# A change to a kernel

A Trainium2 kernel in raw Bass. Each change is traced through the code before it is run; then its result is given, and at the end why.

## The inputs

From the reference program:

~~~python
D_MODEL = 1024
BATCH = 1
SEQ = 512
DEPTH = 2
GLA_HEADS = 4
GLA_DK = 64
GLA_DV = 128
GLA_GATE_RANK = 16
GLA_GATE_TEMP = 16.0
GLA_CHUNK = 64
NSA_HEADS = 8
NSA_KV_GROUPS = 2
NSA_HPG = NSA_HEADS // NSA_KV_GROUPS
NSA_DH = 64
NSA_CMP_BLOCK = 32
NSA_CMP_STRIDE = 16
NSA_CMP_HIDDEN = 128
NSA_SEL_BLOCK = 64
NSA_TOPN = 16
NSA_WINDOW = 512
NSA_QBLOCK = 128
NSA_BRANCHES = 3
SGU_WIDTH = 2 * D_MODEL
SGU_GROUPS = 8
SGU_CHUNK = 128
FFN_HIDDEN = 4 * D_MODEL
NORM_EPS = 1e-6
NEG_BIG = -1e30
POS_BIG = 1e30
EVEN_PROJ_SIZES = (GLA_HEADS * GLA_DK, GLA_HEADS * GLA_DK, GLA_HEADS * GLA_DV, GLA_GATE_RANK, GLA_HEADS * GLA_DV, NSA_HEADS * NSA_DH, NSA_KV_GROUPS * NSA_DH, NSA_KV_GROUPS * NSA_DH, NSA_KV_GROUPS * NSA_DH, NSA_KV_GROUPS * NSA_DH, NSA_KV_GROUPS * NSA_DH, NSA_KV_GROUPS * NSA_DH, NSA_HEADS * NSA_BRANCHES)
EVEN_PROJ_WIDTH = sum(EVEN_PROJ_SIZES)
EVEN_MIX_WIDTH = GLA_HEADS * GLA_DV + NSA_HEADS * NSA_DH
DEPTH_2 = 1
GRID_W = 64
HEAD_DIM = 64
def setup_inputs(seed=0):
    out = dict(first_inputs(seed))
    for name, value in second_inputs(seed + 1).items():
        if name != "x":
            out[name + "_2"] = value
    return out
def setup_inputs(seed=0):
    import zlib
    import numpy as np
    out = dict(_drawn_inputs(seed))
    spreads = {}
    factors = {'nsa_gate_b': 4.689,
     'o_ln_g': 3.8,
     'o_ln_b': 22.564,
     'ln0_b_2': 2.8,
     'b_in_2': 8.0,
     'na_rpb_2': 42.814,
     'swa_sink_2': 64.0,
     'b_out_2': 3.355,
     'ln1_b_2': 2.782,
     'b_ff1_2': 6.871,
     'b_ff2_2': 3.332,
     'ln2_b_2': 2.795}
    for name, (base, spread) in spreads.items():
        noise = np.random.default_rng([zlib.crc32(name.encode()), seed]).standard_normal(out[name].shape)
        drawn = base * np.exp(spread * noise) if base else spread * noise
        out[name] = jnp.asarray(drawn.astype(out[name].dtype))
    for name, factor in factors.items():
        out[name] = (out[name] * factor).astype(out[name].dtype)
    return out
~~~

## The kernel

This version passes the check below. Parts that the changes do not touch are left out, as marked.

~~~python
from contextlib import ExitStack
import numpy as np
import concourse.bass as bass
from concourse import mybir
F32 = mybir.dt.float32
F32R = mybir.dt.float32r
BF16 = mybir.dt.bfloat16
ACT = mybir.ActivationFunctionType
ALU = mybir.AluOpType
AX = mybir.AxisListType
P = 128
T = 512
HT = T // 2
TB = T // P
D = 1024
KC = D // P
# ... lines 17 to 20 left out
HD = 64
# ... lines 22 to 31 left out
BASE, NP = {}, 0
# ... lines 33 to 35 left out
VEC, NV = {}, 0
# ... lines 37 to 39 left out
    VEC[_name] = NV
    NV += _n
CON, NC = {}, 0
# ... lines 43 to 63 left out
        _lo, _hi = max(0, _t - 1) * P, min(TB, _t + 2) * P
        PAIRS.append(("swa", _p, _t, _lo, _hi - _lo))
NU = len(PAIRS)
LAST_OF = {}
for _i, _u in enumerate(PAIRS):
# ... lines 69 to 74 stand in the diff
            i = n - first
            if name.startswith("ffn"):
                return "act" if i % 16 < 8 else "dve"
            if name == "sgu_in":
                return "gelu" if i < 16 else "dve"
# ... lines 80 to 83 left out
READS = {"act": [0], "dve": [0]}
for _n in range(NP):
    _r = panel_reader(_n)
    for _e in READS:
        READS[_e].append(READS[_e][-1] + (_r == _e))
NA_PAIRS = U_SWA - U_NA
BESIDE = set(range(BASE["mix2_in"] + 12, BASE["mix2_branch"]))
QUAD = (2, 3, 4, 5)
LED = ("ffn0", "ffn1", "mix2_in", "ffn2")
TAIL_AT = {"ffn0": 4, "sgu_out": 6, "ffn1": 7, "mix2_out": 9, "ffn2": 11}
NSA_FIRST, NSA_THEN = (7, 6, 4, 5), (2, 3, 0, 1)
BANK = []
# ... lines 96 to 130 left out
def build(nc, stream, x, vec, con, rope, cmp_pos, cmp_w1, cmp_w2, gate_w, w_s, b_s, rpb, mask, out, stop=None):
    with ExitStack() as ctx:
        sems = {}
        def sem(name):
            if name not in sems:
                sems[name] = ctx.enter_context(nc.semaphore(name))
            return sems[name]
# ... lines 138 to 153 left out
        spare = keep("spare", [P, T])
        rs = keep("rs", [P, T])
# ... lines 156 to 158 left out
        vecs = keep("vecs", [P, NV])
# ... lines 160 to 163 left out
        stat = keep("stat", [P, 16, 16])
# ... lines 165 to 167 left out
        def at(name, shape, kb, dt=F32):
            assert shared + int(kb * 1024) + int(np.prod(shape[1:])) * 4 <= nc.sbuf_usable_end, name
            return nc.alloc_sbuf_tensor_at(name, shape, dt, offset=shared + int(kb * 1024))
        xb = at("xb", [P, KC, 2, T], 0, F32R)
        acc = at("acc", [P, KC, T], 32)
# ... lines 173 to 178 stand in the diff
        g_v = at("g_v", [P, TB, T], 32)
        g_s = at("g_s", [P, 2 * TB, 2, P], 40)
        g_q = at("g_q", [P, 2, T], 48)
        g_k = at("g_k", [P, 2, T], 52)
# ... lines 183 to 228 left out
        ps = [ctx.enter_context(nc.psum_tensor(f"ps{i}", [P, T], F32)) for i in range(8)]
        ident = cons[:, CON["ident"]:CON["ident"] + P]
        mean_w = cons[:, CON["mean"]:CON["mean"] + P]
        def col(table, i=0):
            return vecs[:, VEC[table] + i:VEC[table] + i + 1]
        def con_col(name):
            return cons[:, CON[name]:CON[name] + 1]
# ... lines 236 to 238 left out
        taken = {"act": sem("act_taken"), "dve": sem("dve_taken")}
        setup = sem("setup")
        def act_split(act, n, more=0, panels_more=0):
# ... lines 242 to 247 left out
            nc.scalar.activation(ring[:, m % RING, 0], raw[:, m % RING], ACT.Copy).then_inc(hi_done, 1)
        def dve_split(dve, n, more=0):
# ... lines 250 to 253 left out
            nc.vector.tensor_tensor(ring[:, m % RING, 1], raw[:, m % RING], ring[:, m % RING, 0].bitcast(F32),
                                    ALU.subtract).then_inc(lo_done, 1)
        def pe_free_bank(pe, bank, n, more=0):
            before = [m for m in range(max(0, n - 64), n) if bank in BANKS[m]]
            if before and panel_reader(before[-1]) != "gelu":
                r = panel_reader(before[-1])
                pe.wait_ge(taken[r], READS[r][before[-1] + 1] + more)
# ... lines 261 to 263 left out
        def pe_panel(pe, n, operand, ready=None, more=0, free_more=0, blocks=range(KC), bank=None, free=True,
# ... lines 265 to 268 left out
            bank = ps[BANK[n]] if bank is None else bank
            blocks = list(blocks)
            for i, k in enumerate(blocks):
                if ready is not None:
                    pe.wait_ge(ready[0], ready[1] + k + 1)
# ... lines 274 to 286 left out
        def act_item(act, i, dst, src):
            act.wait_ge(sem("xf_ready"), i + 1)
            nc.scalar.activation(dst[:, 0], src, ACT.Copy).then_inc(sem("xhi_ready"), 1)
        def pool_item(pool, i, dst, src):
            pool.wait_ge(sem("xhi_ready"), i + 1)
            nc.gpsimd.tensor_tensor(dst[:, 1], src, dst[:, 0].bitcast(F32), ALU.subtract).then_inc(sem("xlo_ready"), 1)
# ... lines 293 to 297 left out
        def half(s):
            return slice(HT * s, HT * s + HT)
        def act_square(act, i, k, src):
            if 8 * i + k >= 2:
                act.wait_ge(sem("sq_summed"), 8 * i + k - 1)
            nc.scalar.activation(sq[:, k % 2], src, ACT.Square).then_inc(sem("sq_ready"), 1)
        def pool_squares(pool, i):
            for k in range(1, KC - 1):
                pool.wait_ge(sem("sq_ready"), 8 * i + k + 1)
                pool.wait_ge(sem("sq_summed"), 8 * i + (k if k > 1 else 0))
                nc.gpsimd.tensor_tensor(part[:, :], sq[:, 0] if k == 1 else part[:, :], sq[:, k % 2], ALU.add)\
                    .then_inc(sem("sq_summed"), 2 if k == 1 else 1)
        def pe_squares(pe, i):
            pe.wait_ge(sem("sq_summed"), 8 * i + 7)
            nc.tensor.matmul(ps[7][:, :], mean_w, part[:, :], start=True, stop=False)
            pe.wait_ge(sem("sq_ready"), 8 * i + 8)
            nc.tensor.matmul(ps[7][:, :], mean_w, sq[:, 1], start=False, stop=True).then_inc(sem("sq_summed"), 1)
        STEPS = ([("rs", 0), ("step", 0), ("out", 0), ("step", 1), ("split", 0), ("step", 2), ("out", 1), ("step", 3),
                  ("out", 2), ("out", 3), ("split", 1), ("step", 4), ("step", 5), ("split", 2), ("step", 6), ("split", 3),
                  ("step", 7), ("last", 0)],
                 [("rs", 1)] + [("step", k) for k in range(7)] + [("split", 4), ("step", 7), ("last", 1), ("split", 5),
# ... lines 319 to 325 stand in the diff
                    n, bank = n0 + q, q // 2 + (0 if s else 4)
                    if s == 0:
# ... lines 328 to 334 stand in the diff
                                                  stop=(k == KC - 1 and w == 1))
                    if s == 1:
                        mm.then_inc(panel_done, 1)
                    elif q % 2 == 1:
                        mm.then_inc(sem("tail_a"), 1)
                    after(s, q)
        def pe_hold(pe, bank, count):
            for _ in range(count):
                nc.tensor.matmul(bank[:, :], ident, cons[:, CON["scan"]:CON["scan"] + HT], start=True, stop=True)
        HOLD = {"ffn0": (0, 3), "ffn1": (0, 3), "mix2_in": (7, 9), "ffn2": (3, 3)}
        def pe_quad(pe, name, ready, after):
            n0 = BASE[name]
            for s in range(2):
                for k in range(KC):
                    if s == 0 and k % 2 == 0:
                        pe.wait_ge(lo_done, n0 + k // 2 + 1)
                    if k == 0:
                        if s == 0:
                            pe_free(pe, n0 + 1)
                        pe_hold(pe, ps[QUAD[1]][:, half(s)], HOLD[name][s])
                    pe.wait_ge(*ready(s, k))
                    for c in range(4):
                        if s == 0 and k == 0:
                            pe_free(pe, n0 + c)
# ... lines 359 to 373 left out
        def tail_out(eng, name, s, p):
            n0, t0 = tail_base(name)
            if s == 0:
                eng.wait_ge(sem("tail_out"), t0 + p + 1)
            else:
                eng.wait_ge(taken["dve"], READS["dve"][n0 + 2 * p + 2])
        def dve_tail(dve, name, s, p, dst):
            n0, t0 = tail_base(name)
            if s == 0:
                dve.wait_ge(sem("tail_a"), t0 + p + 1)
            else:
                dve.wait_ge(panel_done, n0 + 2 * p + 2)
            src = ps[p if s else 4 + p][:, :].rearrange("p (c t) -> p c t", c=2)
            two = dst[:, 4 + 2 * p:6 + 2 * p, half(s)]
            ins = nc.vector.tensor_tensor(two, two, src, ALU.add)
            if s == 0:
                ins.then_inc(sem("tail_out"), 1)
            else:
                ins.then_inc(taken["dve"], 2)
        def act_post_full(act, r, k):
            nc.scalar.activation(xf[:, k], acc[:, k], ACT.Square).then_inc(sem("post_sq"), 1)
        def act_post_square(act, r, name, s, p):
# ... lines 396 to 398 left out
            nc.scalar.activation(xf[:, 2 * p:2 * p + 2, half(s)], acc[:, 4 + 2 * p:6 + 2 * p, half(s)], ACT.Square)\
                .then_inc(sem("post_sq"), 1)
        def pool_post_full(pool, r):
            pool.wait_ge(sem("base_ready"), 1 if r == 1 else 2)
            for k in range(4):
                pool.wait_ge(sem("post_sq"), 8 * r + k + 1)
                if k > 0:
                    pool.wait_ge(sem("post_part"), POST_PART[r] + k)
                nc.gpsimd.tensor_tensor(part[:, :], part[:, :], xf[:, k], ALU.add).then_inc(sem("post_part"), 1)
        def pool_post_half(pool, r, s, q):
            pool.wait_ge(sem("post_sq"), 8 * r + 4 + 2 * s + q // 2 + 1)
# ... lines 410 to 412 left out
        def pe_post(pe, r, s):
            if r == 0:
                pe.wait_ge(sem("post_part"), 5 * s + 5)
                nc.tensor.matmul(ps[6 + s][:, half(s)], mean_w, part[:, half(s)], start=True, stop=False)
                pe.wait_ge(sem("post_sq"), 4 * s + 4)
                nc.tensor.matmul(ps[6 + s][:, half(s)], mean_w, xf[:, 3, 0:HT], start=False, stop=False)
                mm = nc.tensor.matmul(ps[6 + s][:, half(s)], mean_w, xf[:, 3, HT:T], start=False, stop=True)
            else:
                pe.wait_ge(sem("post_part"), POST_PART[r] + (5 + s + 1 if r == 2 else 4 + 3 * s + 3))
                nc.tensor.matmul(ps[6 + s][:, half(s)], mean_w, part[:, half(s)], start=True, stop=False)
                pe.wait_ge(sem("post_sq"), 8 * r + (6 + s + 1 if r == 2 else 4 + 2 * s + 2))
                mm = nc.tensor.matmul(ps[6 + s][:, half(s)], mean_w, xf[:, 3, half(s)], start=False, stop=True)
            mm.then_inc(sem("post_summed"), 1)
        def act_post_sd(act, r, s):
            act.wait_ge(sem("post_summed"), 2 * r + s + 1)
            nc.scalar.activation(ps[6 + s][:, half(s)], ps[6 + s][:, half(s)], ACT.Sqrt,
                                 bias=con_col("eps6") if r in (0, 2) else 0.0).then_inc(sem("post_sd"), 1)
        def dve_post_rs(dve, chain, r, s):
            dve.wait_ge(sem("post_sd"), 2 * r + s + 1)
            chain(nc.vector.reciprocal(ps[6 + s][:, half(s)], ps[6 + s][:, half(s)]))
        def dve_post_scale(dve, r, s, k, g):
            nc.vector.scalar_tensor_tensor(out=acc[:, k, half(s)], in0=acc[:, k, half(s)], scalar=col("norm_g", g * KC + k),
                                           in1=ps[6 + s][:, half(s)], op0=ALU.mult, op1=ALU.mult).then_inc(sem("post_ready"), 1)
        def dve_post_add(dve, r, s, k):
            dve.wait_ge(sem("post_ready"), 16 * r + 8 * s + k + 1)
            nc.vector.tensor_tensor(h[:, k, half(s)], h[:, k, half(s)], acc[:, k, half(s)], ALU.add)\
                .then_inc(sem("h_ready"), 1)
# ... lines 440 to 464 left out
        def act_boundary(act, r, name, g_pre, square):
            def hi(s, k):
                act.wait_ge(sem("h_ready"), 16 * r + 8 * s + k + 1)
# ... lines 468 to 497 left out
        def pre_ready(name):
            return lambda s, k: (sem("pre_lo"), PRE_AT[name] + 8 * s + k + 1)
        def dve_pre_lo(dve, g, k):
            dve.wait_ge(sem("pre_hi"), k + 1)
            nc.vector.scalar_tensor_tensor(out=xa[:, k, 1], in0=h[:, k], scalar=col("norm_g", g * KC + k),
                                           in1=xa[:, k, 0].bitcast(F32), op0=ALU.mult, op1=ALU.subtract)\
# ... lines 504 to 508 left out
        def pe_pair(pe, n, ready):
# ... lines 510 to 512 left out
            for k in range(KC):
                pe.wait_ge(ready[0], ready[1] + k + 1)
# ... lines 515 to 529 left out
        def pool_mean_full(pool, m, src, ready):
            for k in range(1, 4):
                pool.wait_ge(*ready(k))
                if k > 1:
                    pool.wait_ge(sem("mean_part"), MEAN_PART[m] + k - 1)
                nc.gpsimd.tensor_tensor(part[:, :], src[:, 0] if k == 1 else part[:, :], src[:, k], ALU.add)\
                    .then_inc(sem("mean_part"), 1)
        def pe_mean(pe, m, s, src, ready):
            if m > 0:
                pe.wait_ge(sem("mean_part"), MEAN_PART[m] + 3)
                nc.tensor.matmul(ps[2 - 2 * s][:, half(s)], mean_w, part[:, half(s)], start=True, stop=False)
            for k in range(0 if m == 0 else 4, KC):
                pe.wait_ge(*ready(k))
                mm = nc.tensor.matmul(ps[2 - 2 * s][:, half(s)], mean_w, src[:, k, half(s)], start=(m == 0 and k == 0),
                                      stop=k == KC - 1)
            mm.then_inc(sem("mean_summed"), 1)
        def dve_centre(dve, m, s, k, src):
            if k == 0:
# ... lines 548 to 566 stand in the diff
            chain(nc.vector.reciprocal(ps[6 + s][:, half(s)], ps[6 + s][:, half(s)]))
        def dve_norm(dve, m, s, k, g):
            nc.vector.scalar_tensor_tensor(out=h[:, k, half(s)], in0=h[:, k, half(s)], scalar=col(g, k), in1=ps[6 + s][:, half(s)],
                                           op0=ALU.mult, op1=ALU.mult).then_inc(sem("normed"), 1)
        def act_ln_out(act, m, s, k, b):
            act.wait_ge(sem("normed"), 16 * m + 8 * s + k + 1)
            nc.scalar.activation(xa[:, k, 0, half(s)], h[:, k, half(s)], ACT.Identity, bias=col(b, k))\
                .then_inc(sem("ln_hi"), 1)
            act.wait_ge(sem("ln_hi"), 16 * m + 8 * s + k + 1)
            nc.scalar.activation(h[:, k, half(s)], h[:, k, half(s)], ACT.Identity, bias=col(b, k)).then_inc(sem("ln_h"), 1)
        def pool_ln_lo(pool, m, s, k):
            pool.wait_ge(sem("ln_h"), 16 * m + 8 * s + k + 1)
            nc.gpsimd.tensor_tensor(xa[:, k, 1, half(s)], h[:, k, half(s)], xa[:, k, 0, half(s)].bitcast(F32),
                                    ALU.subtract).then_inc(sem("ln_lo"), 1)
# ... lines 581 to 587 stand in the diff
            for j in range(4, 2 * KC):
                pe_panel(pe, base + j, xa if j < KC else xb, (sem("ff_lo"), u0) if j == KC else None)
            def turn(g):
                for j in range(2 * KC):
                    n = base + j
                    if j < 4:
                        pe.wait_ge(taken["dve"], READS["dve"][base] + KC * (g - 1) + 4 + j + 1)
                    else:
                        r = panel_reader(n - 4)
                        pe.wait_ge(taken[r], READS[r][n - 3] + KC * g)
                    pe_panel(pe, n, xa if j < KC else xb,
                             (sem("ff_lo"), u0 + KC * g) if j == KC else None, more=2 * KC * g, free=False,
                             bank=ps[j % 4])
            with pe.Fori(1, 3) as g:
                turn(g)
# ... lines 603 to 610 stand in the diff
            def panel(g, j):
                if j >= 1 and j <= KC:
                    act.wait_ge(sem("ff_sq"), u0 + j + KC * g)
                    nc.scalar.activation(xb[:, j - 1, 0], ffsq[:, (j - 1) % 2], ACT.Copy).then_inc(sem("ff_hi"), 1)
                if j < KC:
# ... lines 616 to 619 left out
                    b = 0.0 if bias is None else vecs[:, bass.ds(VEC[bias] + j + KC * g, 1)]
                    at = QUAD[j] if g is first and j < 4 else j % 4
                    nc.scalar.activation(relu[:, j % 2], ps[at][:, :], ACT.Relu, bias=b).then_inc(taken["act"], 1)
            first = 0
            for j in range(2 * KC):
# ... lines 625 to 627 left out
                if s == "ffn2" and j < KC:
                    nc.scalar.activation(acc[:, j], h[:, j], ACT.Identity, scale=ALPHA, bias=col("b_ff2", j))\
                        .then_inc(sem("acc_begun"), 1)
                if squares is not None and j >= KC:
                    act_square(act, squares, j - KC, h[:, j - KC])
# ... lines 633 to 636 left out
            for j in range(2 * KC - 4):
                act_split(act, base + 6 * KC + j)
                if squares is not None and j == 2:
                    act.wait_ge(sem("sq_summed"), 8 * squares + KC)
                    nc.scalar.activation(part[:, :], ps[7][:, :], ACT.Square, scale=ROOT8, bias=con_col("eps8"))\
                        .then_inc(sem("base_ready"), 1)
# ... lines 643 to 648 left out
        def post_full(act, s, r, k):
            n = tail_base(s)[0] - 4 + k
            act.wait_ge(taken["dve"], READS["dve"][n + 1])
            act_post_full(act, r, k)
        def dve_ffn(dve, s):
            base = BASE[s]
            u0 = 4 * KC * FFNS.index(s)
            def square(g, j):
                dve.wait_ge(taken["act"], READS["act"][base] + j + 1 + KC * g)
# ... lines 658 to 660 left out
                nc.vector.tensor_tensor(xb[:, j, 1], ffsq[:, j % 2], xb[:, j, 0].bitcast(F32),
                                        ALU.subtract).then_inc(sem("ff_lo"), 1)
            def gather(g, j):
# ... lines 664 to 668 left out
                else:
                    if g is first:
                        dve.wait_ge(sem("acc_begun"), k + 1)
                    else:
                        dve.wait_ge(taken["dve"], READS["dve"][base] + k + 1 + KC * (g - 1))
                    ins = nc.vector.tensor_tensor(acc[:, k], acc[:, k], src, ALU.add)
# ... lines 675 to 689 left out
                        gather(g, j)
            for j in range(2 * KC - 4):
                dve_split(dve, base + 6 * KC + j)
                if j < KC:
# ... lines 694 to 699 stand in the diff
            kind, p, t, k0, nk = PAIRS[i]
            if i >= 1:
                pe.wait_ge(sem("at_max" if PAIRS[i - 1][0] == "na" else "at_probs"), 2 * i)
            q = {"na": a_q, "swa": w_q}.get(kind, n_q)
# ... lines 704 to 781 left out
        def act_attention(act, first, last, buffers, early, beside, out):
            probs, turned = buffers
            for i in range(first, last + 2):
                if i < last:
                    kind, p, t, k0, nk = PAIRS[i]
                    for g in range(2):
# ... lines 788 to 792 left out
                        nc.scalar.activation(probs[:, i % 2, g, 0:nk], src, ACT.Exp, bias=stat[:, NMAX, s:s + 1],
                                             accum_out=stat[:, SUM, s:s + 1]).then_inc(sem("at_probs"), 1)
# ... lines 795 to 872 left out
        def dve_outs(dve, name, count, scale=None):
            for k in range(4):
# ... lines 875 to 877 left out
                bank = ps[4 + (count + k) % 2][:, :]
# ... lines 879 to 889 left out
        def act_value(act, n, bias=0.0):
# ... lines 891 to 914 left out
        def _(sp):
            sp.dma_start(cons[:, :], con).then_inc(setup, 16)
            sp.dma_start(vecs[:, :], vec).then_inc(setup, 16)
# ... lines 918 to 939 left out
        def _(pool):
# ... lines 941 to 968 left out
            for s in range(2):
                for q in range(3):
                    for c in range(2):
                        if q == 0 and c == 0:
                            continue
                        pool.wait_ge(sem("post_sq"), 4 * s + q + 1)
                        if 2 * q + c > 1:
                            pool.wait_ge(sem("post_part"), 5 * s + 2 * q + c - 1)
                        nc.gpsimd.tensor_tensor(part[:, half(s)], xf[:, 0, 0:HT] if 2 * q + c == 1 else part[:, half(s)],
                                                xf[:, q, half(c)], ALU.add).then_inc(sem("post_part"), 1)
# ... lines 979 to 983 left out
            pool.wait_ge(sem("h_ready"), 4 * KC)
# ... lines 985 to 989 left out
            for k in range(2 * KC):
                pool.wait_ge(sem("xhi_ready"), ITEM["sgu"] + k + 1)
                nc.gpsimd.tensor_tensor(ylo[:, k].rearrange("p (t d) -> p t d", t=TB),
                                        u[:, k].rearrange("p (t d) -> p t d", t=TB),
                                        yhi[:, :, k * P:(k + 1) * P].bitcast(F32), ALU.subtract)\
                    .then_inc(sem("xlo_ready"), 1)
            for k in range(1, 6):
                pool.wait_ge(sem("post_sq"), 16 + k + 1)
                if k > 1:
                    pool.wait_ge(sem("post_part"), POST_PART[2] + k - 1)
                nc.gpsimd.tensor_tensor(part[:, :], xf[:, 0] if k == 1 else part[:, :], xf[:, k % 4], ALU.add)\
                    .then_inc(sem("post_part"), 1)
            for s in range(2):
                pool.wait_ge(sem("post_sq"), 16 + 6 + s + 1)
                pool.wait_ge(sem("post_part"), POST_PART[2] + 5 + s)
# ... lines 1005 to 1010 stand in the diff
            for q in range(3):
                pool_post_half(pool, 3, 1, q)
            pool.wait_ge(panel_done, BASE["ffn1"] + 64)
            pool.dma_start(ropes[:, :, :], rope).then_inc(sem("rope_in"), 16)
# ... lines 1015 to 1022 left out
            def mask_rpb(hd):
                pool.wait_ge(sem(f"rpb_in{hd % 4}"), 16 * (hd // 4 + 1))
                v = t2[:, hd % 4].rearrange("p (s c) -> p s c", c=NA_W)
                m = cons[:, CON["nacol"]:CON["nacol"] + NA_W].unsqueeze(1).to_broadcast([P, 14, NA_W])
                nc.gpsimd.tensor_tensor(v, v, m, ALU.add).then_inc(sem("rpb_masked"), 1)
# ... lines 1028 to 1038 left out
            def pool_ln(m, name, src, lo):
                n0 = tail_base(name)[0]
# ... lines 1041 to 1048 left out
        def _(pe):
# ... lines 1050 to 1082 left out
            def gla_outputs(first):
# ... lines 1084 to 1087 left out
                for t in (first, first + 1):
                    for odd in range(2):
                        bank = ps[(6 if t % 2 else 4) + odd]
# ... lines 1091 to 1096 left out
                for t in (first, first + 1):
                    for p in range(2):
                        for odd in range(2):
                            bank = ps[(6 if t % 2 else 4) + odd]
# ... lines 1101 to 1240 left out
            for s in range(2):
                for j in range(4):
# ... lines 1243 to 1247 left out
                    bank = ps[NSA_THEN[j] if s else NSA_FIRST[j]]
# ... lines 1249 to 1258 left out
            def sums(r):
                def tail(s, q):
                    if s == 1 and q == 0:
                        pe_post(pe, r, 0)
                def quad(s, k):
                    if s == 0 and k == 2:
                        pe_post(pe, r, 1)
                return tail, quad
# ... lines 1267 to 1279 left out
            for s in range(2):
                for k in range(KC):
                    if s == 0 and k % 2 == 0:
                        pe.wait_ge(lo_done, B + k // 2 + 1)
                    if s == 0 and k == 0:
                        pe.wait_ge(taken["dve"], READS["dve"][B - 4])
                    if s == 1 and k == 0:
                        pe_hold(pe, ps[V_BANKS[0][2]][:, half(0)], 4)
                    pe.wait_ge(*pre_ready("sgu_in")(s, k))
                    v_blocks(0, k, (2 * s, 2 * s + 1))
                    sums(1)[1](s, k)
            for g in range(1, 4):
                if g == 1:
                    pe.wait_ge(taken["dve"], READS["dve"][B])
# ... lines 1294 to 1350 left out
            for s in range(2):
                pe_free_bank(pe, 0 if s else 4, O + 12)
                for q in range(4):
# ... lines 1354 to 1361 left out
                                                  stop=(i == 1 and k == KC - 1 and w == 1))
                    if s == 1:
                        mm.then_inc(panel_done, 1)
                        if q == 0:
# ... lines 1366 to 1378 stand in the diff
                n = M2 + i
                pe_panel(pe, n, xa)
                if n - 1 in VT:
                    pe_value(pe, n - 1)
# ... lines 1383 to 1386 left out
            def beside_na(i):
# ... lines 1388 to 1391 left out
                for c in range(6):
# ... lines 1393 to 1398 left out
                    pe.wait_ge(taken["act"], READS["act"][M2 + 13 + c])
# ... lines 1400 to 1410 left out
            for c in range(KC):
                n = BASE["mix2_branch"] + c
                pe_panel(pe, n, xb, (sem("o_lo"), 0) if c == 0 else None, blocks=range(4), last=False)
                if c >= 2:
                    pe.wait_ge(sem("branch_taken"), c - 1)
                pe_panel(pe, n, xb, (sem("o_lo"), 0) if c == 0 else None, blocks=range(4, 8), free=False,
                         bank=ps[6 + c % 2])
            for k in range(4):
                pe_panel(pe, BASE["mix2_out"] + k, xs, item_ready("mixed") if k == 0 else None)
            def pe_ln(m, name, src):
                n0, t0 = tail_base(name)
                def tail(s, q):
                    if s == 1 and q == 0:
                        pe_mean(pe, m, 0, src, lambda k: (sem("tail_out"), t0 + k // 2 - 1))
# ... lines 1425 to 1432 left out
            tail, quad = pe_ln(1, "mix2_out", h)
# ... lines 1434 to 1438 left out
        def _(act):
# ... lines 1440 to 1448 left out
            nc.scalar.activation(ps[7][:, :], ps[7][:, :], ACT.Sqrt, bias=con_col("eps6")).then_inc(sem("pre_sd"), 1)
# ... lines 1450 to 1456 left out
            def gla_logs():
                for p in range(2):
                    chain(nc.scalar.activation(g_t[:, p], g_t[:, p], ACT.Exp, scale=-1.0))
                for p in range(2):
                    nc.scalar.activation(g_t[:, p], g_t[:, p], ACT.Ln, bias=con_col("one")).then_inc(sem("gla_ln"), 1)
# ... lines 1462 to 1481 left out
            def gla_out(t):
                for odd in range(2):
                    bank = ps[(6 if t % 2 else 4) + odd]
# ... lines 1485 to 1488 left out
            for i in range(21):
                n = M0 + i
                act_split(act, n)
                if i == 0:
                    act.wait_ge(taken["dve"], 1)
                    nc.scalar.activation(misc[32:64, :], misc[32:64, :], ACT.Sigmoid,
                                         bias=vecs[32:64, VEC["nsa_gate_b"]:VEC["nsa_gate_b"] + 1])\
# ... lines 1496 to 1515 left out
                if i == 19:
                    act.wait_ge(sem("gla_ssq"), TB)
                    nc.scalar.activation(stat[:, 1, 0:16], stat[:, 0, 0:16], ACT.Sqrt, scale=1.0 / P,
                                         bias=con_col("eps6")).then_inc(sem("gla_sd"), 1)
# ... lines 1520 to 1563 left out
            def square_nsa(s, q):
                if s == 0:
                    act.wait_ge(sem("tail_out"), q + 1)
                else:
                    act.wait_ge(taken["dve"], READS["dve"][BASE["mix0_nsa"] + q + 1])
                if s == 1:
                    if q < 3:
                        act.wait_ge(sem("post_part"), max(1, 2 * q + 1))
                    else:
                        act.wait_ge(sem("post_summed"), 1)
                nc.scalar.activation(xf[:, q].rearrange("p (c t) -> p c t", c=2), acc[:, 2 * q:2 * q + 2, half(s)], ACT.Square)\
                    .then_inc(sem("post_sq"), 1)
# ... lines 1576 to 1591 left out
            def v_copy(t):
                v_sums(0, t)
                nc.scalar.activation(v_tok[:, t, 0:T], ps[V_BANKS[0][t]][:, :], ACT.Copy).then_inc(sem("v_copied"), 1)
            def pre_square(k):
                if k >= 4:
                    act.wait_ge(sem("pre_part"), max(1, k - 4))
                nc.scalar.activation(xf[:, k % 4], h[:, k], ACT.Square).then_inc(sem("pre_sq"), 1)
# ... lines 1599 to 1608 left out
            nc.scalar.activation(ps[2][:, :], ps[2][:, :], ACT.Sqrt, bias=con_col("eps6")).then_inc(sem("pre_sd"), 1)
# ... lines 1610 to 1614 left out
            for t in range(TB):
                nc.scalar.activation(v_tok[:, t, 0:T], v_tok[:, t, 0:T], ACT.Gelu_apprx_tanh,
                                     scale=stat[:, 15, TB + t:TB + t + 1]).then_inc(sem("v_gelu"), 1)
            for g in range(1, 4):
# ... lines 1619 to 1622 left out
                for t in range(TB):
                    v_sums(g, t)
                    nc.scalar.activation(v_tok[:, t, g * T:(g + 1) * T], ps[V_BANKS[g][t]][:, :], ACT.Gelu_apprx_tanh,
                                         scale=stat[:, 15, TB + t:TB + t + 1]).then_inc(sem("v_gelu"), 1)
                act_split(act, B + 4 * g + 4)
            for i in range(2 * KC):
# ... lines 1629 to 1631 left out
                act.wait_ge(taken["dve"], READS["dve"][n + 1])
                nc.scalar.activation(u[:, i], u[:, i], ACT.Gelu_apprx_tanh).then_inc(sem("u_gelu"), 1)
                if i == 1:
                    act.wait_ge(sem("wsum_ready"), 1)
                    for c in range(2):
                        ins = nc.scalar.activation(wsum[:, 4 * c:4 * c + 4].rearrange("p g d -> p (g d)"), ps[4 + c][:, :],
                                                   ACT.Copy, scale=float(D))
                    ins.then_inc(sem("wsum_out"), 1)
                    act.wait_ge(sem("vn_var"), TB)
                    nc.scalar.activation(stat[:, 1, 0:TB], stat[:, 0, 0:2 * TB:2], ACT.Sqrt, bias=con_col("eps6"))\
# ... lines 1642 to 1647 left out
            def square_out(s, q):
                if q == 3:
                    if s == 0:
                        act.wait_ge(sem("tail_out"), TAIL_AT["sgu_out"] + 1)
                        act.wait_ge(sem("post_part"), POST_PART[2] + 3)
                    else:
                        act.wait_ge(taken["dve"], READS["dve"][B + 16])
                    nc.scalar.activation(xf[:, 2:4, half(s)], acc[:, 6:8, half(s)], ACT.Square).then_inc(sem("post_sq"), 1)
            for j in range(13):
                act_split(act, B + j)
                if j >= 2 and j % 2 == 0:
                    k = j // 2 - 1
                    act.wait_ge(taken["dve"], READS["dve"][B + j])
                    if k >= 4:
# ... lines 1662 to 1680 stand in the diff
                    split_to("mix2_in", 1 + (0, 2, 5).index(k))
            for k in range(KC):
                act_var_square(act, 0, 1, k, lnsq)
            act_var_sd(act, 0, 1)
            for k in range(KC):
                act_ln_out(act, 0, 1, k, "ln0_b")
            for q in (4, 5, 6):
                split_to("mix2_in", q)
            for i in range(12):
# ... lines 1690 to 1692 left out
                b = col("b_in", i)
                if i < 4:
                    quad_out(act, "mix2_in", i)
                    nc.scalar.activation(a_q[:, i], ps[BANK[n]][:, :], ACT.Identity, bias=bqa[:, i:i + 1],
                                         scale=HD ** -0.5).then_inc(taken["act"], 1)
                elif i < 8:
                    copy_out(n, a_k[:, i - 4], ACT.Identity, bias=b)
# ... lines 1700 to 1721 left out
            def sigmoid(j):
                act.wait_ge(taken["act"], READS["act"][BASE["mix2_gate"] + j + 1])
# ... lines 1724 to 1764 left out
        def _(dve):
# ... lines 1766 to 2017 left out
            dve.wait_ge(taken["act"], READS["act"][BASE["mix0_nsa"]])
# ... lines 2019 to 2032 left out
            nc.vector.reciprocal(stat[:, 15, TB:2 * TB], stat[:, 15, 0:TB]).then_inc(sem("v_rs"), 1)
# ... lines 2034 to 2046 left out
            def mix_bias(k):
# ... lines 2048 to 2050 left out
                nc.vector.scalar_tensor_tensor(out=bmix[:, k], in0=wsum[:, k // 2], scalar=col("sgu_b", k), in1=bs[:, k // 2],
                                               op0=ALU.mult, op1=ALU.add).then_inc(sem("bmix"), 1)
            def v_normalise(t):
                nc.vector.tensor_scalar(v_tok[:, t], v_tok[:, t], stat[:, 5, 2 * t:2 * t + 1], stat[:, 2, t:t + 1],
                                        ALU.subtract, ALU.mult).then_inc(sem("v_normed"), 1)
            def mix_out(k):
                dve.wait_ge(sem("mixed_v"), k + 1)
                dve.wait_ge(sem("bmix"), k + 1)
                bias = bmix[:, k].unsqueeze(1).to_broadcast([P, TB, P])
# ... lines 2060 to 2065 left out
                nc.vector.tensor_tensor(u[:, k], u[:, k], sq[:, k % 2], ALU.mult).then_inc(sem("xf_ready"), 1)
            for i in range(2 * KC):
# ... lines 2068 to 2071 left out
                nc.vector.tensor_tensor(u[:, i], ps[BANK[n]][:, :], rs[:, :], ALU.mult).then_inc(taken["dve"], 1)
# ... lines 2073 to 2092 left out
            def out_sgu(s, q):
                if q == 3:
# ... lines 2095 to 2099 left out
                    ins = nc.vector.tensor_copy(acc[:, 6:8, half(s)], src)
                    if s == 0:
                        ins.then_inc(sem("tail_out"), 1)
                    else:
                        ins.then_inc(taken["dve"], 4)
            for j in range(13):
                dve_split(dve, B + j)
                if j % 2 == 1:
                    dve.wait_ge(panel_done, B + j + 1)
                    nc.vector.tensor_copy(acc[:, j // 2], ps[BANK[B + j]][:, :]).then_inc(taken["dve"], 2)
            dve_boundary(dve, chain, 2, 5, "ffn1", 6, out_sgu)
# ... lines 2111 to 2144 stand in the diff
            for q in (4, 5, 6):
                split_to("mix2_in", q)
            def rope_out(c):
                dve.wait_ge(sem("rope_turn"), c + 1)
                s = HD ** -0.5 if c < 4 else 1.0
                nc.vector.scalar_tensor_tensor(out=rtmp2[0][:, :], in0=rtmp[:, c % 2], scalar=s, in1=ropes[:, 0],
                                               op0=ALU.mult, op1=ALU.mult)
                chain(nc.vector.scalar_tensor_tensor(out=rtmp2[1][:, :], in0=ps[3][:, :], scalar=s,
                                                     in1=ropes[:, 1], op0=ALU.mult, op1=ALU.mult))
                dst = w_q[:, c] if c < 4 else w_k[:, 0]
                nc.vector.tensor_tensor(dst, rtmp2[0][:, :], rtmp2[1][:, :], ALU.add).then_inc(sem("rope_out"), 1)
# ... lines 2156 to 2200 left out
            for k in range(4):
                dve_split(dve, B + k)
                dve.wait_ge(panel_done, B + k + 1)
                nc.vector.tensor_tensor(h[:, k], h[:, k], ps[BANK[B + k]][:, :], ALU.add).then_inc(taken["dve"], 1)
# ... lines 2205 to 2235 left out
def packed(inputs):
# ... lines 2237 to 2302 left out
        for half in (0, ROPE_HALF):
# ... lines 2304 to 2313 left out
    def stacked(m):
        return np.tile(m.reshape(2, HD, P).transpose(1, 0, 2).reshape(HD, 2 * P), (2, 1))
# ... lines 2316 to 2337 left out
~~~

## The check

Each version is built for the chip and then run in the instruction-level simulator with its race detector on. The run must end, and the outputs must be finite and agree with the reference within bounds. A version can fail by a data race, a semaphore race, a deadlock, NaN or inf, wrong values, a read of memory that it has not written, or a refusal by the build. The simulator fills memory that was never written with NaN and refuses most reads of bytes that still belong to an earlier tile. The race detector takes semaphore waits and drains, with what follows from them, as order. Queue order serves between TensorE's matmuls and transposes, except in the row-tile case below; on another engine it does not order a compute instruction's write after an earlier compute instruction's read, whatever the distance. It also counts as data races, when nothing orders them, two engines on one PSUM bank and 32-partition quadrant, reads included; two matmuls from different row tiles of one tiling mode into one bank and quadrant; and two Pool instructions in which different Q7 cores both read or both write the same 16 partitions, the cores being counted from each operand's start partition. A wait on an engine's compute instruction covers its earlier compute instructions. Most reads of SBUF or PSUM bytes last written under another tensor's name are refused, padding included.

## Change 1, to the kernel above

~~~diff
--- before.py
+++ after.py
@@ -69,6 +69,8 @@
     LAST_OF[("nsa" if _u[0] in ("sel", "win") else _u[0], _u[1])] = _i
 ENDS = {_i: _n for _n, _i in LAST_OF.items()}
 ROOT8 = float(np.sqrt(8e-6))
+ROOT8_LN = float(np.sqrt(8e-5))
+GAIN = 14
 def panel_reader(n):
     for name, first, count in [(s, BASE[s], c) for s, c in STAGES]:
         if first <= n < first + count:
@@ -173,6 +175,7 @@
         relu = at("relu", [P, 2, T], 48)
         ffsq = at("ffsq", [P, 2, T], 52)
         lnsq = at("lnsq", [P, KC, HT], 48)
+        lneps = at("lneps", [P, T], 56)
         xfh = nc.alloc_sbuf_tensor_at("xfh", [P, KC, HT], F32, offset=xf_at)
         g_at = at("g_at", [P, 4, TB, P], 0)
         g_ke = at("g_ke", [P, 2, TB, 2, P], 8)
@@ -319,7 +322,7 @@
                                                                   ("split", 6)])
         def tail_base(name):
             return BASE[name] + dict(STAGES)[name] - 4, TAIL_AT[name]
-        def pe_tail(pe, name, operand, after):
+        def pe_tail(pe, name, operand, after, inside=lambda s, q, k: None):
             n0, _ = tail_base(name)
             for s in range(2):
                 for q in range(4):
@@ -328,7 +331,10 @@
                         pe.wait_ge(lo_done, n + 1)
                     if q % 2 == 0:
                         pe_free_bank(pe, bank, n0)
+                    if name == "ffn1" and bank == 5:
+                        pe.wait_ge(sem("base_centred"), KC)
                     for k in range(KC):
+                        inside(s, q, k)
                         for w, xx in ((0, 0), (0, 1), (1, 0)):
                             mm = nc.tensor.matmul(ps[bank][:, half(q % 2)], ring[:, n % RING, w, k * P:(k + 1) * P],
                                                   operand[:, k, xx, half(s)], start=(k == 0 and w == 0 and xx == 0),
@@ -548,19 +554,78 @@
                 dve.wait_ge(sem("mean_summed"), 2 * m + s + 1)
             nc.vector.tensor_tensor(h[:, k, half(s)], src[:, k, half(s)], ps[2 - 2 * s][:, half(s)], ALU.subtract)\
                 .then_inc(sem("centred"), 1)
+        def pool_base_sum(pool):
+            pool.wait_ge(sem("h_ready"), 48)
+            for k in range(1, KC):
+                if k > 1:
+                    pool.wait_ge(sem("base_sum"), k - 1)
+                nc.gpsimd.tensor_tensor(spare[:, :], h[:, 0] if k == 1 else spare[:, :], h[:, k], ALU.add)\
+                    .then_inc(sem("base_sum"), 1)
+        def pe_base_mean(pe):
+            pe.wait_ge(sem("base_sum"), KC - 1)
+            nc.tensor.matmul(ps[5][:, :], mean_w, spare[:, :], start=True, stop=True).then_inc(sem("base_mean"), 1)
+        def dve_base_centre(dve, k):
+            dve.wait_ge(sem("base_mean"), 1)
+            dve.wait_ge(sem("sq_ready"), 8 * 2 + KC)
+            nc.vector.tensor_tensor(h[:, k], h[:, k], ps[5][:, :], ALU.subtract).then_inc(sem("base_centred"), 1)
+        def acc_final(s, k):
+            n0, t0 = tail_base("ffn1")
+            if k < 4:
+                return taken["dve"], READS["dve"][n0 - 4 + k + 1]
+            if s == 0:
+                return sem("tail_out"), t0 + k // 2 - 1
+            return taken["dve"], READS["dve"][n0 + 2 * (k // 2) - 2]
+        def pe_gain_mean(pe, s, blocks):
+            for k in blocks:
+                pe.wait_ge(*acc_final(s, k))
+                if k == 0:
+                    pe.wait_ge(sem("gain"), 1)
+                    pe.wait_ge(sem("base_ready"), 2)
+                mm = nc.tensor.matmul(ps[6 + s][:, half(1 - s)], stat[:, GAIN, k:k + 1].to_broadcast([P, P]),
+                                      acc[:, k, half(s)], start=k == 0, stop=k == KC - 1)
+                if k == KC - 1:
+                    mm.then_inc(sem("mean_summed"), 1)
+        def act_scale_sd(act, s):
+            act.wait_ge(sem("post_summed"), 2 * 3 + s + 1)
+            nc.scalar.activation(rs[:, half(s)], ps[6 + s][:, half(s)], ACT.Sqrt).then_inc(sem("post_sd"), 1)
+            act.wait_ge(sem("post_sd"), 2 * 3 + s + 1)
+            nc.scalar.activation(lneps[:, half(s)], rs[:, half(s)], ACT.Square, scale=ROOT8_LN).then_inc(sem("eps_sq"), 1)
+        def dve_gain(dve, s, k):
+            if k == 0:
+                dve.wait_ge(sem("mean_summed"), s + 1)
+            dve.wait_ge(sem("post_sq"), 8 * 3 + (k + 1 if k < 4 else 4 + 2 * s + k // 2 - 1))
+            nc.vector.scalar_tensor_tensor(out=acc[:, k, half(s)], in0=acc[:, k, half(s)], scalar=col("norm_g", 7 * KC + k),
+                                           in1=ps[6 + s][:, half(1 - s)], op0=ALU.mult, op1=ALU.subtract)\
+                .then_inc(sem("gained"), 1)
+        def dve_base_scale(dve, s, k):
+            if k == 0:
+                dve.wait_ge(sem("post_sd"), 2 * 3 + s + 1)
+                dve.wait_ge(sem("base_centred"), KC)
+            nc.vector.tensor_tensor(h[:, k, half(s)], h[:, k, half(s)], rs[:, half(s)], ALU.mult)\
+                .then_inc(sem("base_scaled"), 1)
+        def dve_join(dve, s, k):
+            dve.wait_ge(sem("base_scaled"), 8 * s + k + 1)
+            dve.wait_ge(sem("gained"), 8 * s + k + 1)
+            nc.vector.tensor_tensor(h[:, k, half(s)], h[:, k, half(s)], acc[:, k, half(s)], ALU.add)\
+                .then_inc(sem("centred"), 1)
         def act_var_square(act, m, s, k, squares):
             act.wait_ge(sem("centred"), 16 * m + 8 * s + k + 1)
             if s == 1 and k == 0:
                 act.wait_ge(sem("var_summed"), 2 * m + 1)
             nc.scalar.activation(squares[:, k], h[:, k, half(s)], ACT.Square).then_inc(sem("var_sq"), 1)
         def pe_var(pe, m, s, squares):
+            if m == 0:
+                pe.wait_ge(sem("eps_sq"), s + 1)
+                nc.tensor.matmul(ps[6 + s][:, half(s)], mean_w, lneps[:, half(s)], start=True, stop=False)
             for k in range(KC):
                 pe.wait_ge(sem("var_sq"), 16 * m + 8 * s + k + 1)
-                mm = nc.tensor.matmul(ps[6 + s][:, half(s)], mean_w, squares[:, k], start=k == 0, stop=k == KC - 1)
+                mm = nc.tensor.matmul(ps[6 + s][:, half(s)], mean_w, squares[:, k], start=k == 0 and m > 0,
+                                      stop=k == KC - 1)
             mm.then_inc(sem("var_summed"), 1)
         def act_var_sd(act, m, s):
             act.wait_ge(sem("var_summed"), 2 * m + s + 1)
-            nc.scalar.activation(ps[6 + s][:, half(s)], ps[6 + s][:, half(s)], ACT.Sqrt, bias=con_col("eps5"))\
+            nc.scalar.activation(ps[6 + s][:, half(s)], ps[6 + s][:, half(s)], ACT.Sqrt,
+                                 bias=con_col("eps5") if m > 0 else 0.0)\
                 .then_inc(sem("var_sd"), 1)
         def dve_var_rs(dve, chain, m, s):
             dve.wait_ge(sem("var_sd"), 2 * m + s + 1)
@@ -581,7 +646,7 @@
         def ln_ready(m):
             return lambda s, k: (sem("ln_lo"), 16 * m + 8 * s + k + 1)
         FFNS = ("ffn0", "ffn1", "ffn2")
-        def pe_ffn(pe, s, ready, after, squares=None, tail=None):
+        def pe_ffn(pe, s, ready, after, squares=None, tail=None, inside=lambda s, q, k: None):
             base = BASE[s]
             u0 = 4 * KC * FFNS.index(s)
             pe_quad(pe, s, ready, after)
@@ -603,8 +668,10 @@
             for j in range(2 * KC - 4):
                 if j == 1 and squares is not None:
                     pe_squares(pe, squares)
+                    if s == "ffn1":
+                        pe_base_mean(pe)
                 pe_panel(pe, base + 6 * KC + j, xa if j < KC else xb, (sem("ff_lo"), u0 + 3 * KC) if j == KC else None)
-            pe_tail(pe, s, xb, tail)
+            pe_tail(pe, s, xb, tail, inside)
         def act_ffn(act, s, bias=None, r=None, squares=None):
             base = BASE[s]
             u0 = 4 * KC * FFNS.index(s)
@@ -694,6 +761,8 @@
                     square(last, j)
                 else:
                     gather(last, j)
+                if s == "ffn1" and 2 <= j < 2 + KC:
+                    dve_base_centre(dve, j - 2)
             dve_split(dve, base + 7 * KC + 4)
         rows = (slice(0, HD), slice(HD, P))
         def pe_scores(pe, i):
@@ -1005,6 +1074,7 @@
                 nc.gpsimd.tensor_tensor(part[:, half(s)], part[:, half(s)], xf[:, 2, half(s)], ALU.add)\
                     .then_inc(sem("post_part"), 1)
             pool_squares(pool, 2)
+            pool_base_sum(pool)
             pool_post_full(pool, 3)
             for q in range(3):
                 pool_post_half(pool, 3, 0, q)
@@ -1366,13 +1436,24 @@
                             pe_post(pe, 2, 0)
                     elif q == 3:
                         mm.then_inc(sem("tail_a"), 1)
-            pe_ffn(pe, "ffn1", pre_ready("ffn1"), sums(2)[1], 2, sums(3)[0])
-            pe_mean(pe, 0, 0, h, lambda k: (sem("h_ready"), 48 + k + 1))
+            def tail3(s, q):
+                if (s, q) == (0, 3):
+                    pe_gain_mean(pe, 0, range(6))
+                if (s, q) == (1, 0):
+                    pe_post(pe, 3, 0)
+                if (s, q) == (1, 1):
+                    pe_gain_mean(pe, 1, range(4))
+                if (s, q) == (1, 3):
+                    pe_gain_mean(pe, 1, (4, 5))
+            def inside3(s, q, k):
+                if (s, q, k) == (1, 0, 3):
+                    pe_gain_mean(pe, 0, (6, 7))
+            pe_ffn(pe, "ffn1", pre_ready("ffn1"), sums(2)[1], 2, tail3, inside3)
             pe_var(pe, 0, 0, lnsq)
+            pe_gain_mean(pe, 1, (6, 7))
             pe_post(pe, 3, 1)
             def quad0(s, k):
                 if s == 0 and k == 7:
-                    pe_mean(pe, 0, 1, h, lambda i: (sem("h_ready"), 48 + KC + i + 1))
                     pe_var(pe, 0, 1, lnsq)
             pe_quad(pe, "mix2_in", ln_ready(0), quad0)
             for i in range(4, 12):
@@ -1662,19 +1743,21 @@
                         act.wait_ge(sem("post_part"), POST_PART[2] + 1)
                     nc.scalar.activation(xf[:, k % 4], acc[:, k], ACT.Square).then_inc(sem("post_sq"), 1)
             act_boundary(act, 2, "ffn1", 6, square_out)
+            nc.scalar.activation(stat[:, GAIN, 0:KC], vecs[:, VEC["norm_g"] + 7 * KC:VEC["norm_g"] + 8 * KC], ACT.Copy,
+                                 scale=1.0 / D).then_inc(sem("gain"), 1)
             act_ffn(act, "ffn1", r=3, squares=2)
             def split_to(name, q):
                 act_split(act, BASE[name] + q - AHEAD)
             for p in range(2):
                 act_post_square(act, 3, "ffn1", 0, p)
-            act_post_sd(act, 3, 0)
+            act_scale_sd(act, 0)
+            for k in range(KC):
+                act_var_square(act, 0, 0, k, lnsq)
             for p in range(2):
                 act_post_square(act, 3, "ffn1", 1, p)
+            act_var_sd(act, 0, 0)
             split_to("mix2_in", 0)
-            for k in range(KC):
-                act_var_square(act, 0, 0, k, lnsq)
-            act_var_sd(act, 0, 0)
-            act_post_sd(act, 3, 1)
+            act_scale_sd(act, 1)
             for k in range(KC):
                 act_ln_out(act, 0, 0, k, "ln0_b")
                 if k in (0, 2, 5):
@@ -2111,34 +2194,29 @@
             dve_ffn(dve, "ffn1")
             def split_to(name, q):
                 dve_split(dve, BASE[name] + q - AHEAD)
-            def post3(s, k):
-                dve_post_scale(dve, 3, s, k, 7)
-                if k >= 1:
-                    dve_post_add(dve, 3, s, k - 1)
-                if k == KC - 1:
-                    dve_post_add(dve, 3, s, k)
+            def rejoin(s):
+                for k in range(KC):
+                    dve_base_scale(dve, s, k)
+                    if k > 0:
+                        dve_join(dve, s, k - 1)
+                dve_join(dve, s, KC - 1)
             for p in range(2):
                 dve_tail(dve, "ffn1", 0, p, acc)
-            dve_post_rs(dve, chain, 3, 0)
             for k in range(KC):
-                post3(0, k)
-                if k in (3, 7):
-                    dve_tail(dve, "ffn1", 1, k // 4, acc)
+                dve_gain(dve, 0, k)
+            rejoin(0)
+            for p in range(2):
+                dve_tail(dve, "ffn1", 1, p, acc)
+            dve_var_rs(dve, chain, 0, 0)
+            dve_norm(dve, 0, 0, 0, "ln0_g")
+            split_to("mix2_in", 0)
+            for k in range(1, KC):
+                dve_norm(dve, 0, 0, k, "ln0_g")
+                if k in (3, 5, 7):
+                    split_to("mix2_in", (k - 1) // 2)
             for k in range(KC):
-                dve_centre(dve, 0, 0, k, h)
-            split_to("mix2_in", 0)
-            dve_var_rs(dve, chain, 0, 0)
-            for k in range(KC):
-                dve_norm(dve, 0, 0, k, "ln0_g")
-            dve_post_rs(dve, chain, 3, 1)
-            post3(1, 0)
-            post3(1, 1)
-            for k in range(2, KC):
-                post3(1, k)
-                if k in (2, 4, 6):
-                    split_to("mix2_in", k // 2)
-            for k in range(KC):
-                dve_centre(dve, 0, 1, k, h)
+                dve_gain(dve, 1, k)
+            rejoin(1)
             dve_var_rs(dve, chain, 0, 1)
             for k in range(KC):
                 dve_norm(dve, 0, 1, k, "ln0_g")
~~~

### Trace

1. The diff, hunk by hunk:
 - Adds constants ROOT8_LN = sqrt(8e-5) and GAIN = 14, a row of `stat`.
 - Adds `lneps` [P,T] at 56 KB, 2 KiB per partition.
 - `pe_tail` gains an `inside` callback and, for ffn1 on bank 5, a wait on `base_centred` >= 8.
 - New helpers: `pool_base_sum` (spare), `pe_base_mean` (ps[5]), `dve_base_centre` (h, ps[5]), `acc_final`, `pe_gain_mean` (ps[6+s], half(1-s)), `act_scale_sd` (ps[6+s] half(s) to rs, then lneps), `dve_gain` (acc, ps[6+s] half(1-s)), `dve_base_scale`, `dve_join`.
 - `pe_var` and `act_var_sd` take eps from `lneps` when m == 0.
 - `pe_ffn` places the base mean and passes `inside`; `dve_ffn` places the centring; Pool gets the base sum.
 - PE: `tail3` and `inside3` replace `sums(3)[0]`; both `pe_mean(pe, 0, ...)` calls go.
 - ACT: a gain copy and reordered tail work. DVE: gain, rejoin and norm replace post3 and centre.

2. Arithmetic. LayerNorm of h + g*acc/sd equals that of sd*h + g*acc with eps times sd². `lneps` holds 8e-5*sd² on every partition. Summing 128 partitions through `mean_w` (1/1024) gives 1e-5*sd². `stat[:, GAIN, k]` is g/D; broadcast over 128 columns as stationary operand it puts mean(g*acc) on every output partition. Both terms are centred before the join, so the algebra agrees with the old path.

3. Bank 5. Its former holder is `QUAD[3]`, the first-pass panel 3, long consumed through the `taken` and `ff_lo` waits of the later passes. `pe_base_mean` writes it once `base_sum` is 7. `dve_base_centre` for j = 2..9 waits `base_mean` >= 1 and `sq_ready` >= 24, so the squares of h have been made before h is altered. The tail enters bank 5 at s=0, q=2, and waits `base_centred` >= 8. This closes.

4. Counts. `mean_summed` formerly rose by two for m = 0 and still does, once per `pe_gain_mean` half; m = 1 waits for 3 and 4. `centred` gets 8 per half from `dve_join`. `post_sd` reaches 7 and 8 from the first activation of `act_scale_sd`; `dve_base_scale` waits 7+s. `eps_sq` is 1 then 2. No mismatch appears in the printed lines; other consumers of `h_ready` above 48, if any, lie in lines left out.

5. Accumulation flags in bank 6. The gain group for s=0 starts at (0,3) with k = 0..5 into `ps[6][:, 256:512]` and continues in `inside3` at (1,0,3) with k = 6,7. `pe_post(pe, 3, 0)` runs as `after(1, 0)`, so after q=0's loop, and its `start=True` targets `ps[6][:, 0:256]`. The Trainium skill's PSUM page states that a first matmul clears the written bits of the whole bank on its quadrants but leaves the data. Could this break the gain sum? The gain group has already ended with stop at k = 7, so its data stay. For s=1, gain k = 0..5 and then 6,7 go into `ps[7][:, 0:256]`, all before `pe_post(pe, 3, 1)`; `pe_var(pe, 0, 0)` between them is in bank 6. This closes too.

6. Liveness of bank 6. The gain in `ps[6][:, 256:512]` is read by `dve_gain(dve, 0, k)`, k = 0..7, after `mean_summed` >= 1. That count rises when PE finishes gain k = 7 in `inside3`. PE then completes q=0 and issues `pe_post(pe, 3, 0)`, which writes `ps[6][:, 0:256]`: same bank, same four quadrants, different columns. What makes PE wait for DVE's reads? `pe_post` with r=3 waits only for
 `post_part` >= POST_PART[3] + 7 and `post_sq` >= 24 + 4 + 2 = 30.
`post_sq` comes from ACT squares, `post_part` from Pool adds. The squares for s=0 need the s=0 tail sums, made by `dve_tail`, which stands in front of the gains on the DVE queue. The reverse direction exists: `dve_gain` k = 6,7 waits `post_sq` >= 24 + 4 + 0 + 3 - 1 = 30, the very value that helps release PE. So DVE's last two gain reads cannot start before the squares that PE needs are done, while PE waits for nothing from those reads.

7. Could another PE wait cover it? `gained` is waited on only by `dve_join`. `acc_final(1, k)` for k < 4 comes at (1,1), after the post, and concerns the earlier `taken["dve"]` counts. `acc_final(1, 4)` waits the first s=1 `dve_tail`, which does follow `rejoin(0)` on DVE, but it stands at (1,3), after the post has been issued. At (1,0), `pe_free_bank` for bank 0 concerns a panel before n0. None follows the gains. Lines 396 to 398 and 410 to 412 are left out; they sit ahead of the ACT squares and inside the Pool adds. A wait there on DVE's k = 6,7 gains would close a cycle, because those gains wait for the squares.

8. The same bank meets ACT. `act_scale_sd(act, 0)` waits `post_summed` >= 7 and reads `ps[6][:, 0:256]`, again without waiting for `gained`. DVE orders its own `dve_base_scale` after `post_sd`, but its gains come before that wait. ACT's read and DVE's gain reads of bank 6 are therefore unordered as well. The PSUM page counts such pairs as collisions whatever the columns, reads against reads included, and the check counts them as data races.

9. The s=1 half, briefly. `pe_gain_mean(pe, 1, (6, 7))` finishes in bank 7, then `pe_post(pe, 3, 1)` writes `ps[7][:, 256:512]` while `dve_gain(dve, 1, k)` reads `ps[7][:, 0:256]`. It has the same shape: `post_sq` and `post_part` gate PE, `gained` does not.

10. Other places. `pe_var(pe, 0, 0)` starts on bank 6 after PE's (1,3) wait on the s=1 `dve_tail`, behind all s=0 gains, so it is ordered. `lneps` and `rs` are written by ACT under their own names before PE and DVE read them. What else sits at 56 KB, and prior users of `spare` and of `stat` row 14, are left out.

11. Weighing. No deadlock, count fault or wrong algebra shows. The gain means share banks 6 and 7 with the post sums, and steps 6 and 8 give PE-write against DVE-read and ACT-read against DVE-read with no wait between them. The forecast is an unordered PSUM bank access in bank 6, met first in the ffn1 tail.

Verdict before the run: it fails with a data race (chance of passing: 5 in 100).

### Result

The version failed with a data race.

~~~text
PsumBankConflict: PSUM bank conflict (core 0): DVE READ(ps6) and the earlier PE WRITE(ps6) both use PSUM bank 6, partitions 0-31, and nothing orders them: the earlier instruction is PE instruction #6422 and engine DVE is only synchronized with PE instructions through #6405.
Prior Instruction I-7173 :  PE Matmult wait:S[post_sq]>=30 out=[dt.float32@ps6_set:[[512, 128], [1, 256]]] in=[dt.float32@xf_53_set+1536:[[2048, 128], [1, 256]], dt.float32@cons_60_set+128:[[1220, 128], [1, 128]]] start_tensor_calc=False stop_tensor_calc=True tile_size=(128, 128) tile_position=(0, 0)  update:S[post_summed]++1
Current Instruction I-16632 : DVE TensorScalarPtr wait:S[post_sq]>=25 out=[dt.float32@acc_68_set:[[4096, 128], [1, 256]]] in=[dt.float32@acc_68_set:[[4096, 128], [1, 256]], dt.float32@vecs_59_set+56:[[241, 128], [1, 1]], dt.float32@ps6_set+256:[[512, 128], [1, 256]]] op0=AluOpType.mult reverse0=False op1=AluOpType.subtract reverse1=False apply_transpose=False is_tensor_scalar_addr=False is_scalar_tensor_tensor=True is_tensor_tensor_scan=False negate_second_output=False  update:S[gained]++1
~~~

## Trying a fix

Steps 6, 8 and 9 found this. PE #6422 (I-7173, `post_sq` >= 30) is `pe_post(pe, 3, 0)` writing `ps6` columns 0-255; DVE I-16632 (`post_sq` >= 25) is `dve_gain(dve, 0, 0)` reading columns 256-511, synchronized only through #6405. The repair must separate gain means from banks 6 and 7.

~~~diff
--- before.py
+++ after.py
@@ -580,7 +580,8 @@
                 pe.wait_ge(*acc_final(s, k))
                 if k == 0:
+                    pe.wait_ge(*acc_final(s, 3 + 2 * s))
                     pe.wait_ge(sem("gain"), 1)
                     pe.wait_ge(sem("base_ready"), 2)
-                mm = nc.tensor.matmul(ps[6 + s][:, half(1 - s)], stat[:, GAIN, k:k + 1].to_broadcast([P, P]),
+                mm = nc.tensor.matmul(ps[2 - 2 * s][:, half(s)], stat[:, GAIN, k:k + 1].to_broadcast([P, P]),
                                       acc[:, k, half(s)], start=k == 0, stop=k == KC - 1)
                 if k == KC - 1:
@@ -596,5 +597,5 @@
             dve.wait_ge(sem("post_sq"), 8 * 3 + (k + 1 if k < 4 else 4 + 2 * s + k // 2 - 1))
             nc.vector.scalar_tensor_tensor(out=acc[:, k, half(s)], in0=acc[:, k, half(s)], scalar=col("norm_g", 7 * KC + k),
-                                           in1=ps[6 + s][:, half(1 - s)], op0=ALU.mult, op1=ALU.subtract)\
+                                           in1=ps[2 - 2 * s][:, half(s)], op0=ALU.mult, op1=ALU.subtract)\
                 .then_inc(sem("gained"), 1)
         def dve_base_scale(dve, s, k):
@@ -1442,8 +1443,6 @@
                 if (s, q) == (1, 0):
                     pe_post(pe, 3, 0)
-                if (s, q) == (1, 1):
-                    pe_gain_mean(pe, 1, range(4))
                 if (s, q) == (1, 3):
-                    pe_gain_mean(pe, 1, (4, 5))
+                    pe_gain_mean(pe, 1, range(6))
             def inside3(s, q, k):
                 if (s, q, k) == (1, 0, 3):
~~~

Banks 2 and 0 served the old means. `acc_final(0, 3)` orders bank 2 after the last gathers; `acc_final(1, 5)` orders bank 0 after its tail read, so the second mean starts only at (1, 3). Later `mix2_in` writes wait on `ln_lo`, behind the gain reads. No semaphore count or space total changes. Left-out users of `spare`, of the bytes at 56 KB or of `BANK` could still expose a second fault, so passing is likelier than not. Chance of passing: 68 in 100.

The patched version passed the check.

The run confirms that banks 2 and 0, with the two `acc_final` waits, leave no race that the check finds; the patched version was not run on a chip. It cures bank 6. The try's "must" for banks 6 and 7 is too strong. On DVE the s = 1 gains stand behind `split_to("mix2_in", 1)`. On ACT the split of the same panel stands behind `act_scale_sd(act, 1)`, which waits for `post_summed` >= 8 from `pe_post(pe, 3, 1)`. If `dve_split` waits for ACT's split, as its read of `ring` needs (lines 250 to 253 are left out), `pe_post(pe, 3, 1)` and ACT's read of bank 7 were ordered before those gains already. The move to bank 0, which gives up starting the s = 1 mean at (1, 1), also keeps the gains' reads apart from `pe_var(pe, 0, 1, lnsq)`, whose first matmul into bank 7 waits only for `eps_sq` >= 2 and not for them. The cause's "must separate" is too strong for bank 6: PE waiting for `gained` >= 8 before `pe_post(pe, 3, 0)` would order it too (not run). The new wait `acc_final(0, 3)` was not tested alone.

## Why change 1 failed

The deciding rule is the check's, on bank and quadrant whatever the columns. Before the change the means stood in `ps[2 - 2 * s]`, apart from the post sums. A chip is harmed where the two meet in time: the Trainium skill's PSUM page reports `PSUM_COLLISION` and wrong reads for a TensorE write against a VectorE read, disjoint columns included (this kernel: not run on a chip).

The trace in hindsight. The forecast was right, by the right cause. Step 6 decided it. One clause of step 7 is too wide: on the printed code a wait on the gains inside Pool's adds (lines 410 to 412) would close no cycle, since the gains wait for ACT's squares and for `mean_summed`, not for those adds. Step 7 leaned on left-out lines 396 to 398 and 410 to 412; the result settles that no wait there orders the pair. Step 8 named a further pair, ACT against DVE in bank 6, which the printed code leaves unordered. Step 9 missed an order: `gained` does not gate PE there, but the s = 1 gains come after `pe_post(pe, 3, 1)` and after ACT's read of bank 7, through the splits of `mix2_in` panel 1, as far as the left-out `dve_split` wait is what its operands need. The message shows neither bank 7 nor ACT's read. In the patched version neither pair shares a bank, as its gain means sit in banks 2 and 0. Step 10's unseen users of `spare`, of `stat` row 14 and of the space at 56 KB raise no error in the patched version.

To carry over. When a change places a second result in the unused half of a PSUM bank, check that every access to that bank and quadrant by another engine is ordered against the reader of that result, before it or after it, through any chain of waits: separate columns do not separate the accesses, by the PSUM page and by this check.
